# A change to a kernel

A Trainium2 kernel in raw Bass. Each change is traced through the code before it is run; then its result is given, and at the end why.

## The inputs

From the reference program:

~~~python
D_MODEL = 1024
BATCH = 1
SEQ = 1024
DEPTH = 2
DEC_BATCH = 8
DEC_SEQ = 1
PAST_LEN = 4096
PAGE_SIZE = 128
N_AB = (DEPTH + 1) // 2
N_C = DEPTH // 2
SB_HEADS = 8
SB_HEAD_DIM = 64
SB_WIDTH = SB_HEADS * SB_HEAD_DIM
SB_BLOCK = 128
SB_LOGIT_BIAS_INIT = -8.0
GDN_HEADS = 4
GDN_DK = 128
GDN_DV = 128
GDN_WIDTH = GDN_HEADS * GDN_DV
GDN_CONV_DIM = GDN_HEADS * (2 * GDN_DK + GDN_DV)
CONV_W = 4
GDN_CHUNK = 64
AB_SIZES = (SB_WIDTH, SB_WIDTH, SB_WIDTH, SB_WIDTH, GDN_CONV_DIM, GDN_WIDTH, GDN_HEADS, GDN_HEADS)
AB_IN = 4 * SB_WIDTH + GDN_CONV_DIM + GDN_WIDTH + 2 * GDN_HEADS
AB_OUT = SB_WIDTH + GDN_WIDTH
RET_HEADS = 4
RET_DK = D_MODEL // RET_HEADS
RET_DV = 2 * D_MODEL // RET_HEADS
RET_WIDTH = RET_HEADS * RET_DV
RET_CHUNK = 128
ROPE_BASE = 10000.0
C_SIZES = (RET_HEADS * RET_DK, RET_HEADS * RET_DK, RET_WIDTH, RET_WIDTH)
C_IN = 2 * RET_HEADS * RET_DK + 2 * RET_WIDTH
MEM_LEN = 256
XA_HEADS = 4
XA_HEAD_DIM = D_MODEL // XA_HEADS
NORM_EPS = 1e-6
~~~

The reference program's inputs, by name, type and shape:

~~~text
x_prompt: float32 [1, 1024, 1024]
x_sample: float32 [8, 1, 1024]
mem_prompt: float32 [1, 256, 1024]
cache_sb_k: float32 [1, 320, 128, 8, 64]
cache_sb_v: float32 [1, 320, 128, 8, 64]
state_gdn: float32 [1, 8, 4, 128, 128]
state_gdn_conv: float32 [1, 8, 3, 1536]
state_ret: float32 [1, 8, 4, 256, 512]
cache_mem_k: float32 [2, 8, 256, 4, 256]
cache_mem_v: float32 [2, 8, 256, 4, 256]
page_table: int32 [8, 32]
norm_mix_g: float32 [2, 1024]
norm_xa_g: float32 [2, 1024]
w_in_ab: float32 [1, 1024, 4104]
sb_logit_bias: float32 [1, 8]
conv_w_gdn: float32 [1, 4, 1536]
gdn_a_log: float32 [1, 4]
gdn_dt_bias: float32 [1, 4]
gdn_norm_g: float32 [1, 128]
w_out_ab: float32 [1, 1024, 1024]
w_in_c: float32 [1, 1024, 6144]
ret_norm_g: float32 [1, 512]
w_out_c: float32 [1, 2048, 1024]
xa_wq: float32 [2, 1024, 1024]
xa_wk: float32 [2, 1024, 1024]
xa_wv: float32 [2, 1024, 1024]
xa_wo: float32 [2, 1024, 1024]
norm_final_g: float32 [1024]
~~~

## The kernel

This version passes the check below. Parts that the changes do not touch are left out, as marked.

~~~python
import concourse.bass as bass
import numpy as np
from concourse import mybir
from contextlib import ExitStack
from dataclasses import dataclass
D = 1024
T = 1024
S = 8
NT = T + S
MEM = 256
PAST_PAGES = 32
PAGE = 128
N_PHYS = 320
SBH, SBD = 8, 64
GH = 4
# ... lines 16 to 21 left out
NCK = T // CHUNK
EPS = 1e-6
CLIP = 40.0
GDN_SCALE = 128 ** -0.5
AB_Q, AB_K, AB_GATES, AB_V, AB_QKV = 0, 4, 8, 9, 13
# ... lines 27 to 86 left out
    def semaphore(self, name):
        s = self.nc.alloc_semaphore(name)
        self.used = (*self.used, s)
        return s
# ... lines 91 to 114 left out
    def recycle(self, most=100):
        if len(self.used) > most:
            self.nc.all_engine_barrier()
            self.nc.clear_and_free_semaphores(list(self.used))
            self.nc.all_engine_barrier()
            self.used = ()
# ... lines 121 to 145 left out
    nc, ALU, AF, f32, ps = k.nc, k.ALU, k.AF, k.f32, k.ps
    assert n_tiles % 2 == 0
    with ExitStack() as ctx:
        def sem(name):
            return [k.semaphore(k.name(f"{name}{u}")) for u in range(2)]
        raw, loaded, seen = k.raw, k.raw_in, list(k.raw_n)
        stage = ctx.enter_context(nc.sbuf_tensor(k.name("stage"), [128, 2, NT], f32))
        hi_done, lo_done, mm_done, evac_done, stored = (sem(n) for n in ("w_hi_done", "w_lo_done", "mm_done", "evac_done",
                                                                        "stored"))
        def acc(u):
            return ps[:, 3 * u:3 * u + NCH, 0:CH]
        block = ctx.enter_context(nc.Block())
# ... lines 158 to 179 left out
        def _(pool):
            beside(pool, stored)
        @block.vector
        def _(dve):
            def body(i, first, us):
                for u in us:
                    dve.wait_ge(loaded[u], 16 * (i + 1) + 16 * seen[u])
                    if not first:
                        dve.wait_ge(mm_done[u], i)
                    dve.tensor_copy(w_hi[:, u, :], raw[:, u, :]).then_inc(hi_done[u], 1)
                    dve.wait_ge(hi_done[u], i + 1)
                    dve.tensor_tensor(w_lo[:, u, :], raw[:, u, :], w_hi[:, u, :].bitcast(f32),
                                      ALU.subtract).then_inc(lo_done[u], 1)
            seq(dve, n_tiles, body)
        @block.scalar
        def _(act):
            def evacuate(i, u, first, func):
                act.wait_ge(mm_done[u], i + 1)
                if not first:
                    act.wait_ge(stored[u], 16 * i)
                act.activation(stage[:, u, :].rearrange("p (c n) -> p c n", c=NCH), acc(u), func).then_inc(evac_done[u], 1)
            done = 0
            for tiles, func in funcs:
                pairs = (done + tiles) // 2
                if done == 0:
                    for u in range(2):
                        evacuate(0, u, True, func)
                with act.Fori(max(done // 2, 1), pairs) as i:
                    for u in range(2):
                        evacuate(i, u, False, func)
                done += tiles
        @block.tensor
        def _(pe):
            def body(i, first, us):
                for u in us:
                    pe.wait_ge(lo_done[u], i + 1)
                    if not first:
                        pe.wait_ge(evac_done[u], i)
                    for c in range(NCH):
                        for kt in range(KT):
                            o, a, b = ps[:, 3 * u + c, 0:CH], kt * 128, kt * 128 + 128
                            h, l = hi[:, kt, c * CH:c * CH + CH], lo[:, kt, c * CH:c * CH + CH]
                            pe.matmul(o, w_hi[:, u, a:b], h, start=(kt == 0), stop=False)
                            pe.matmul(o, w_hi[:, u, a:b], l, start=False, stop=False)
                            last = pe.matmul(o, w_lo[:, u, a:b], h, start=False, stop=(kt == KT - 1))
                    last.then_inc(mm_done[u], 1)
            seq(pe, n_tiles, body)
# ... lines 227 to 235 left out
def chain(k, passes, hi, lo, final=None, ready=False, next_weights=None, then=None):
    k.recycle()
    nc, ALU, AF, f32, f32r, ps = k.nc, k.ALU, k.AF, k.f32, k.f32r, k.ps
# ... lines 239 to 241 left out
    N = PASS * len(passes)
# ... lines 243 to 250 left out
    with ExitStack() as ctx:
        def sb(name, shape, dt=f32):
            return ctx.enter_context(nc.sbuf_tensor(k.name(name), shape, dt))
        def sem(name):
            return k.semaphore(k.name(name))
        raw, loaded, w_seen = k.raw, k.raw_in, list(k.raw_n)
# ... lines 257 to 262 left out
        stored = [sem(f"stored{u}") for u in range(4)]
# ... lines 264 to 298 left out
        block = ctx.enter_context(nc.Block())
# ... lines 300 to 406 left out
        def _(pool):
            for m in range(1, KT * len(passes)):
                split_low(pool, m).then_inc(lo_done, 1)
# ... lines 410 to 505 left out
def sb_prompt(k, ab, og, cache_k, cache_v, keep):
    k.recycle()
    nc, ALU, AF, f32, f32r, ps = k.nc, k.ALU, k.AF, k.f32, k.f32r, k.ps
# ... lines 509 to 517 left out
    pt, bias_all, qbc, pa, osT, raw, vt = keep.pt, keep.bias_all, keep.qbc, keep.a, keep.osT, keep.kq_raw, keep.vt
# ... lines 519 to 522 left out
        _, c, i = SB_STEPS[t % NS]
        return max(0, 128 * i - 512 * c)
    def top(t):
        _, c, i = SB_STEPS[t % NS]
# ... lines 527 to 532 left out
        p, u, _, _ = step(t)
        return bias_all[:, 2 * p + u:2 * p + u + 1]
    with ExitStack() as ctx:
        def sb(name, shape, dt=f32):
            return ctx.enter_context(nc.sbuf_tensor(k.name(name), shape, dt))
        def sem(name):
            return k.semaphore(k.name(name))
# ... lines 540 to 557 left out
        z_done, zc_done, e_done, l_done, sp_done = (sem(x) for x in ("z", "zc", "e", "l", "sp"))
        acc_done, sum_done, a_done, av_done, og_done, stored, zeroed = (
            sem(x) for x in ("acc", "sum", "a", "av", "og", "stored", "zeroed"))
# ... lines 561 to 565 left out
        block = ctx.enter_context(nc.Block())
# ... lines 567 to 887 left out
        def _(pool):
            pool.memset(zeros[:, :], 0.0).then_inc(zeroed, 1)
            pool.wait_ge(zeroed, 1)
            def later(t):
                n0 = n0_of(t)
                pool.wait_ge(sp_done, t + 1)
                if t >= 2:
                    pool.wait_ge(sum_done, t - 1)
                new, old, x = acc[:, t % 4], acc[:, (t - 2) % 4], sp_[:, t % 3]
                n1 = 512 if top(t) else n0_of(t - 2)
                if n0 < n1:
                    last_op = pool.tensor_tensor(new[:, n0:n0 + 128], x[:, n0:n0 + 128], zeros[:, :], ALU.add)
                if not top(t):
                    pool.wait_ge(acc_done, accs(t - 1))
                    last_op = pool.tensor_tensor(new[:, n1:512], old[:, n1:512], x[:, n1:512], ALU.add)
                last_op.then_inc(acc_done, 1)
            for t in range(NT_):
                if not last_block(t):
                    later(t)
HEAD_MEM, HEAD_Q = 32, 4
HEAD_ORDER = tuple(("mem", n) for n in range(24)) + tuple(("q", n) for n in range(HEAD_Q)) + tuple(
    ("mem", n) for n in range(24, HEAD_MEM))
def head(k, x_t, mem_t, tables, w_ab, w_mem, gains, g_col, hi, lo, ab, mem_kv, keep):
    k.recycle()
    nc, ALU, AF, f32, f32r, ps = k.nc, k.ALU, k.AF, k.f32, k.f32r, k.ps
    N = len(HEAD_ORDER)
    RAW, W, ST = 3, 3, 2
# ... lines 915 to 917 left out
    with ExitStack() as ctx:
        def sb(name, shape, dt=f32):
            return ctx.enter_context(nc.sbuf_tensor(k.name(name), shape, dt))
        def sem(name):
            return k.semaphore(k.name(name))
        x = sb("layer0_in", [128, KT, NT])
        mem, m_hi, m_lo = keep.qbc[:, :, 0:MEM], sb("mem_hi", [128, KT, MEM], f32r), sb("mem_lo", [128, KT, MEM], f32r)
        raw = keep.kq_raw[:, :, :, :].rearrange("p u j n -> p (u j) n")
# ... lines 926 to 929 left out
        x_in = [sem(f"x_in{kt}") for kt in range(KT)]
        loaded = [sem(f"hd_loaded{u}") for u in range(RAW)]
# ... lines 932 to 936 left out
        block = ctx.enter_context(nc.Block())
# ... lines 938 to 1076 left out
TILES_A = 24
# ... lines 1078 to 1084 left out
def sample_buffers(k, ctx):
    nc, f32 = k.nc, k.f32
    def sb(name, shape, dt=f32):
        return ctx.enter_context(nc.sbuf_tensor(k.name(name), shape, dt))
# ... lines 1089 to 1100 left out
def weave(k, w_ab, hi, lo, ab, cache_k, cache_v, page_table, bias, keep):
    k.recycle(0)
    nc, ALU, AF, f32, f32r, ps = k.nc, k.ALU, k.AF, k.f32, k.f32r, k.ps
# ... lines 1104 to 1107 left out
    NE = AB_V - AB_K
    N = NE + TILES_A
    SUMB, CB, OB = 6, 6, 7
    pt, bias_all, qbc, a, osT = keep.pt, keep.bias_all, keep.qbc, keep.a, keep.osT
    with ExitStack() as ctx:
        def sb(name, shape, dt=f32):
            return ctx.enter_context(nc.sbuf_tensor(k.name(name), shape, dt))
        def sem(name):
            return k.semaphore(k.name(name))
        raw = sb("wv_raw", [128, 3, KT * 128])
# ... lines 1118 to 1125 left out
        loaded = [sem(f"w_loaded{n}") for n in range(3)]
        hi_done, lo_done, mm_done, evac_done = sem("w_hi"), sem("w_lo"), sem("mm"), sem("evac")
        stored = [sem(f"w_stored{n}") for n in range(2)]
# ... lines 1129 to 1133 left out
        block = ctx.enter_context(nc.Block())
# ... lines 1135 to 1155 left out
        def _(pool):
            pool.wait_ge(pt_in, 16)
            for s in range(NW):
                for j in range(NJ):
                    if NJ * s + j >= 2:
                        pool.wait_ge(pv_done, NJ * s + j - 1)
                    pages(pool, cache_v, vp, v_in, s, j)
# ... lines 1163 to 1204 left out
        def _(dve):
# ... lines 1206 to 1231 left out
            def sums(s):
# ... lines 1233 to 1279 left out
        def _(act):
            def q_copy(s):
                act.wait_ge(q_rows, s + 1)
                act.copy(qbc[:, s, :], ps[:, 6 + s % 2, :]).then_inc(q_copied, 1)
            def softplus(s):
                act.wait_ge(zc_done, s + 1)
                act.activation(zc[:, :], zc[:, :], AF.Exp).then_inc(e_done, 1)
                act.wait_ge(e_done, s + 1)
                act.activation(zc[:, :], zc[:, :], AF.Ln, bias=k.c("ones")[:, 0:1]).then_inc(l_done, 1)
            def weights(s):
# ... lines 1290 to 1292 left out
                act.activation(a[:, :], zc[:, :], AF.Exp).then_inc(a_done, 1)
            def column(s):
                act.wait_ge(col_done, s + 1)
                act.copy(osT[:, :, s:s + 1], ps[:, CB, W:W + 4].rearrange("p (f o) -> p f o", o=1)).then_inc(os_done, 1)
            def evacuate(n):
                act.wait_ge(mm_done, n + 1)
                if n >= 2:
                    act.wait_ge(stored[n % 2], 16 * (n // 2))
# ... lines 1301 to 1303 left out
                act.dma_start(ab[tile_of(n)], stage[:, n % 2, :]).then_inc(stored[n % 2], 16)
# ... lines 1305 to 1323 left out
            for u in range(2):
                act.wait_ge(stored[u], 16 * len(range(u, N, 2)))
        @block.tensor
        def _(pe):
            def rows(s):
                if s >= 2:
                    pe.wait_ge(q_copied, s - 1)
                for f in range(4):
                    last = pe.matmul(ps[:, 6 + s % 2, f * 128:f * 128 + 128],
                                     qs[:, f, s:s + 1].broadcast_to((128, 128)), k.c("ident"), start=True, stop=True)
                last.then_inc(q_rows, 1)
            def sums(s):
                pe.wait_ge(sp_done, s + 1)
# ... lines 1337 to 1378 left out
            for n in range(NE):
                for c in range(NCH):
                    chunk(n, c)
                if n < 3:
                    rows(2 + 2 * n)
                    rows(3 + 2 * n)
            pe.wait_ge(q_copied, S)
            sums(0)
            for s in range(NW):
                for j in range(NJ):
                    for unit in units_at(NJ * s + j):
                        chunk(NE + unit // NCH, unit % NCH)
                    if j == 0 and s >= 1:
                        columns(s - 1)
                    if j == NJ - 1:
# ... lines 1394 to 1404 stand in the diff
            return ctx.enter_context(nc.sbuf_tensor(k.name(name), shape, f32))
        def sem(name):
            return k.semaphore(k.name(name))
        x = sb("conv_x", [128, N, TAPS - 1 + NT])
        new, buf = sb("conv_new", [128, N, S]), sb("conv_buf", [128, N, S, TAPS - 1])
        w = sb("conv_w", [128, N, TAPS])
        diag = sb("taps", [128, GH, TAPS, 128])
        acc = sb("conv_acc", [128, 2, T])
# ... lines 1413 to 1428 stand in the diff
        def conv_banks(i):
# ... lines 1430 to 1440 stand in the diff
            sp.wait_ge(tail_done, 1)
            sp.dma_start(conv_s.rearrange("t p s j -> p t s j"), tail[:, :, :, :]).then_inc(tail_stored, 16)
            sp.wait_ge(silu_v_done, GH)
            sp.wait_ge(silu_s_done, 1)
# ... lines 1445 to 1457 stand in the diff
                for j in range(TAPS):
                    last = pool.tensor_tensor(diag[:, i, j, :], k.c("ident"),
                                              w[:, NQK + i, j:j + 1].broadcast_to((128, 128)), ALU.mult)
# ... lines 1461 to 1466 stand in the diff
                pe.wait_ge(x_in[t // GROUP], 16)
                pe.wait_ge(diag_done, i + 1)
                if i >= 2:
                    pe.wait_ge(silu_v_done, i - 1)
                for b in range(HALVES):
                    for j in range(TAPS):
# ... lines 1473 to 1480 stand in the diff
                    pe.wait_ge(log_done, t - 1)
                for c in range(NCH):
                    last = pe.matmul(sums(t)[:, c], k.c("ones"), x[:, t, c * CH:c * CH + CH], start=True, stop=True)
# ... lines 1484 to 1489 stand in the diff
                dve.wait_ge(small_in, 32)
                for j in range(TAPS):
                    src = buf[:, :, :, j] if j < TAPS - 1 else new[:, :, :]
                    ws = w[:, :, j:j + 1].broadcast_to((128, N, S))
                    if j == 0:
                        dve.tensor_tensor(acc_s[:, :, :], src, ws, ALU.mult).then_inc(chain_s, 1)
# ... lines 1496 to 1499 left out
                    dve.tensor_tensor(acc_s[:, :, :], acc_s[:, :, :], term[:, :, :], ALU.add).then_inc(chain_s, 1)
                dve.tensor_copy(tail[:, :, :, 0:TAPS - 2], buf[:, :, :, 1:TAPS - 1])
                dve.tensor_copy(tail[:, :, :, TAPS - 2], new[:, :, :]).then_inc(tail_done, 1)
            for t in range(NQK):
                dve.wait_ge(x_in[t // GROUP], 16)
                if t >= 2:
                    dve.wait_ge(silu_done, t - 1)
                a = acc[:, t % 2, :]
                dve.tensor_scalar(a, x[:, t, 0:T], w[:, t, 0:1], None, ALU.mult).then_inc(chain, 1)
                for j in range(1, TAPS):
# ... lines 1510 to 1528 stand in the diff
                if t == 1:
                    act.wait_ge(chain_s, 2 * TAPS - 1)
                    act.activation(y[:, :, T:NT], acc_s[:, :, :], AF.Silu).then_inc(silu_s_done, 1)
                    act.wait_ge(silu_s_done, 1)
                    square(0)
                if t:
                    square(t)
                if t % 2:
                    i = t // 2
# ... lines 1538 to 1543 stand in the diff
                act.wait_ge(ss_done, t + 1)
                if t >= 2:
                    act.wait_ge(y_done, t - 1)
# ... lines 1547 to 1553 stand in the diff
        def sb(name, shape):
            return ctx.enter_context(nc.sbuf_tensor(k.name(name), shape, f32))
        beta = sb("beta", [128, NCK + 1, GH])
# ... lines 1557 to 1680 stand in the diff
    assert NCK == 2 * GH
    NP = 2 * GH
    NI = NCK // 2
    LEVELS = 7
    with ExitStack() as ctx:
        def sb(name, shape):
            return ctx.enter_context(nc.sbuf_tensor(k.name(name), shape, f32))
        def sem(name):
            return k.semaphore(k.name(name))
# ... lines 1690 to 1695 left out
        loaded, v_in, clip_done, exp_done, dec_done = (sem(n) for n in ("loaded", "v_in", "clip", "exp", "dec"))
# ... lines 1697 to 1699 left out
        kt_done, vt_done, kbe_done, kd_done, vb_done, w_done, u_done, wc_done, uc_done, er_done, qe_done = (
# ... lines 1701 to 1703 left out
        se = sb("state_decayed", [128, GH, 128])
# ... lines 1705 to 1708 left out
        st = sb("sample_states", [128, GH, S, 128])
        qkv = sb("sample_qkv", [128, 3 * GH, S])
        kbs, vbs = sb("sample_k_scaled", [128, GH, S]), sb("sample_v_scaled", [128, GH, S])
        s_done, ws_done, vn_done, ds_done, se_done, o_done, p_stored = (
            sem(n) for n in ("s", "ws", "vn", "ds", "se", "o", "p_st"))
        sq_done, ss_done, log_done, r_done, y_done, out_done = (sem(n) for n in ("sq", "ss", "log", "r", "y", "out"))
        qkv_in, scaled_done, decayed, rows_done, st_done, so_done, st_stored = (
            sem(n) for n in ("qkv_in", "scaled", "decayed", "rows", "st", "so", "st_st"))
        st_in = [sem(f"st_in{h}") for h in range(GH)]
        out_stored, gate_in = ([sem(f"{n}{u}") for u in range(2)] for n in ("out_st", "gate_in"))
        ROWS_BANK = (6, 6, 0, 2)
# ... lines 1720 to 1726 left out
        def sums(c):
# ... lines 1728 to 1760 left out
        block = ctx.enter_context(nc.Block())
        @block.sync
        def _(sp):
# ... lines 1764 to 1769 left out
            def load_states(h):
                sp.dma_start(st[:, h], state_in[:, h].rearrange("s p n -> p s n")).then_inc(st_in[h], 16)
# ... lines 1772 to 1777 left out
            def store_states(h):
                sp.wait_ge(st_done, 2 * h + 2)
                sp.dma_start(state_s[:, h].rearrange("s p n -> p s n"), st[:, h]).then_inc(st_stored, 16)
# ... lines 1781 to 1783 left out
            sp.dma_start(qkv[:, :, :], conv[:, :, T:NT].rearrange("t p n -> p t n")).then_inc(qkv_in, 16)
# ... lines 1785 to 1825 left out
        def _(dve):
# ... lines 1827 to 1833 left out
                dve.tensor_tensor(dec[:, :, :], dec[:, :, :], mask(k.c("tri")), ALU.mult).then_inc(dec_done, 1)
# ... lines 1835 to 1842 left out
            def new_states(h):
                dve.wait_ge(rows_done, h + 1)
                dve.wait_ge(decayed, h + 1)
                for n in range(S):
                    rows = ps[:, ROWS_BANK[h] + n // 4, n % 4 * 128:n % 4 * 128 + 128]
# ... lines 1848 to 1904 left out
                            dve.tensor_tensor(t_[:, j, :], half_mask(k.c("ident")), m1[:, j, :],
                                              ALU.subtract).then_inc(t_done, 1)
# ... lines 1907 to 1916 left out
                            dve.tensor_tensor(tt[:, j, :], half_mask(k.c("ident")), half_bank(2, half),
                                              ALU.subtract).then_inc(tt_done, 1)
# ... lines 1919 to 2214 left out
def cross_attend(k, xq, kv, kv0, mem_k, mem_v, s0, og, layer):
    k.recycle()
    nc, ALU, AF, f32, ps = k.nc, k.ALU, k.AF, k.f32, k.ps
# ... lines 2218 to 2229 left out
    with ExitStack() as ctx:
        def sb(name, shape):
            return ctx.enter_context(nc.sbuf_tensor(k.name(name), shape, f32))
        def sem(name):
            return k.semaphore(k.name(name))
# ... lines 2235 to 2240 left out
        head_in, stored = ([sem(f"{n}{u}") for u in range(2)] for n in ("head_in", "stored"))
        (vt_done, v_done, s_done, mx_done, nmx_done, e_done, rs_done, p_done, t_done, pt_done, o_done, oc_done) = (
            sem(n) for n in ("vt", "v", "s", "mx", "nmx", "e", "rs", "p", "t", "pt", "o", "oc"))
# ... lines 2244 to 2260 left out
        block = ctx.enter_context(nc.Block())
# ... lines 2262 to 2344 left out
            def rows(s):
                if s == 0:
                    pe.wait_ge(q_in, 16)
                else:
                    pe.wait_ge(dot_done, s)
                for f in range(KT):
                    last = pe.matmul(ps[:, 6 + f // 4, f % 4 * 128:f % 4 * 128 + 128],
                                     qs[:, f, s:s + 1].broadcast_to((128, 128)), k.c("ident"), start=True, stop=True)
                last.then_inc(rows_done, 1)
# ... lines 2354 to 2515 left out
def first_rotation(k, pool, stored, cc, rope, tiles):
    cs, x, t, qk = tiles
    table, x_in, parts, rotated = (k.semaphore(k.name(n)) for n in ("table", "rot_in", "rot_products", "rotated"))
# ... lines 2519 to 2530 left out
def retention(k, cc, og, gains, ret_const, state_in, state_p, state_s, tiles):
    k.recycle(40)
    nc, ALU, AF, f32, ps = k.nc, k.ALU, k.AF, k.f32, k.ps
    G = RH * NCK
    DV = 4
    NV, NG, NSL = 3, 3, 2
# ... lines 2537 to 2549 left out
    with ExitStack() as ctx:
        def sb(name, shape, dt=f32):
            return ctx.enter_context(nc.sbuf_tensor(k.name(name), shape, dt))
        def sem(name):
            return k.semaphore(k.name(name))
# ... lines 2555 to 2569 left out
        sel = sb("rs_sel", [128, 2, S, 128], k.f32r)
# ... lines 2571 to 2582 left out
            sem(n) for n in ("rows", "scaled", "new", "so", "so_rows", "so_all", "so_copied"))
        zeroed, vr_done, vr_hi_done, vr_lo_done, sel_done, ks_done, qz_done = (
            sem(n) for n in ("zeroed", "vr", "vr_hi", "vr_lo", "sel", "ks", "qz"))
        x_in, parts, rotated = sem("rot_in"), sem("rot_products"), sem("rotated")
# ... lines 2587 to 2597 left out
        block = ctx.enter_context(nc.Block())
        @block.sync
        def _(sp):
# ... lines 2601 to 2606 left out
            def gates(g):
                h, c, cols = at(g)
                if g >= NG:
                    sp.wait_ge(gr_done, index["o", g - NG] + 1)
                sp.dma_start(gate[:, g % NG], cc[C_Z + 4 * h:C_Z + 4 * h + 4, :, cols].rearrange("t p n -> p t n")
                             ).then_inc(gate_in[g % NG], 16)
# ... lines 2613 to 2662 left out
        def _(pe):
# ... lines 2664 to 2670 left out
            def rows(g):
                h, c, cols = at(g)
                if g == 0:
                    pe.wait_ge(vr_hi_done, RH)
                    pe.wait_ge(vr_lo_done, RH)
                if c == 0:
                    pe.wait_ge(sel_done, h + 1)
                if g >= 1:
                    pe.wait_ge(new_done, 2 * g)
                pe.matmul(ps[:, 7, :], sel[:, h % 2, c, :], v_hi[:, :], start=True, stop=False)
                pe.matmul(ps[:, 7, :], sel[:, h % 2, c, :], v_lo[:, :], start=False, stop=True).then_inc(rows_done, 1)
# ... lines 2682 to 2894 left out
        def _(act):
# ... lines 2896 to 2943 left out
            for h in range(RH):
                a = 32 * h
                act.copy(v_hi[a:a + S, :], ps[a:a + S, 7, :]).then_inc(vr_hi_done, 1)
# ... lines 2947 to 2966 left out
        def _(pool):
            def scaled_gate(item):
                i, w = index[item], width(item)
                pool.wait_ge(r_done, i + 1)
                if item[0] == "o":
                    pool.wait_ge(gate_in[item[1] % NG], 16 * (item[1] // NG + 1))
# ... lines 2973 to 2979 left out
            def load(h, j):
# ... lines 2981 to 2984 left out
                pool.dma_start(x[:, :, :], cc[t0:t0 + 2].rearrange("t p n -> p t n")).then_inc(x_in, 16)
            load(1, 0)
            for g in range(G):
# ... lines 2988 to 2990 left out
                if h < RH:
                    for i in ROTATE_AT[g % NCK]:
# ... lines 2993 to 2997 left out
                        pool.wait_ge(x_in, 16 * (2 * h - 1 + i // 4))
# ... lines 2999 to 3015 left out
G_MIX, G_XA, G_FINAL, G_GDN, G_RET, G_W = 0, 16, 32, 40, 41, 45
def trunk_program(nc, ins, outs, upto=99):
# ... lines 3018 to 3022 left out
    def name(x):
        count[0] += 1
        return f"{x}_{count[0]}"
    k.name = name
    with ExitStack() as ctx:
        def scratch(n, shape):
            return nc.dram_tensor(n, shape, f32, kind="Internal").ap()
        ab = scratch("ab", (AB_TILES, 128, NT))
        cc = scratch("cc", (C_TILES, 128, NT))
        og = scratch("og", (16, 128, NT))
        xq = scratch("xq", (KT, 128, NT))
        conv = scratch("conv", (12, 128, NT))
        k.ps = ctx.enter_context(nc.psum_tensor("ps", [128, 8, 512], f32))
        consts = ctx.enter_context(nc.sbuf_tensor("consts_sb", [128, CONST_W], f32))
        sb_mask = ctx.enter_context(nc.sbuf_tensor("sb_mask_sb", [128, 128], f32))
        gains = ctx.enter_context(nc.sbuf_tensor("gains_sb", [128, G_W], f32))
# ... lines 3039 to 3045 left out
        with ExitStack() as stack:
            keep = sample_buffers(k, stack)
            a, b = halves(NT)
            with a as hi, b as lo:
                head(k, ins["x_t"], ins["mem_t"], ((gains[:, :], ins["gains"]), (consts[:, :], ins["consts"]),
                                                   (sb_mask[:, :], ins["sb_mask"])),
                     ins["w_ab"], ins["w_mem"], gains, G_MIX, hi, lo, ab, outs["mem_kv_t"], keep)
                weave(k, ins["w_ab"], hi, lo, ab, ins["cache_k"], ins["cache_v"], ins["page_table"], ins["sb_bias"], keep)
            sb_prompt(k, ab, og, ins["cache_k"], ins["cache_v"], keep)
        x = ctx.enter_context(nc.sbuf_tensor("residual", [128, KT, NT], f32))
        k.x, k.sumsq = x, ctx.enter_context(nc.sbuf_tensor("sumsq", [128, NT], f32))
        k.raw, k.raw_n = ctx.enter_context(nc.sbuf_tensor("w_raw", [128, 2, KT * 128], f32)), [0, 0]
        k.raw_in, k.cached_early = ([nc.alloc_semaphore(f"{n}{u}") for u in range(2)] for n in ("raw_in", "cached_early"))
        k.y_in, k.y_n = [nc.alloc_semaphore(f"in_raw{kt}") for kt in range(KT)], [0] * KT
# ... lines 3060 to 3067 stand in the diff
        if upto < 5:
            return
        k.y = ctx.enter_context(nc.sbuf_tensor("in_raw", [128, KT, CH], f32))
        with nc.sbuf_tensor("w_halves", [128, 2 * KT * KT * 128], k.f32r) as k.w_halves:
            pass
        k.w_words = ctx.enter_context(nc.sbuf_tensor("w_words", [128, 2 * KT * KT * 128], f32))
# ... lines 3074 to 3077 left out
        def queries(layer):
            return Pass(ins["w_xq"], KT * layer, norm=(gains, G_XA + KT * layer), out=xq)
        def attention_next(layer):
            return {"next_weights": (ins["w_xo"], KT * layer),
# ... lines 3082 to 3092 left out
        with a as hi, b as lo:
            chain(k, (attended(0), Pass(ins["w_c"], 0, norm=(gains, G_MIX + KT), out=cc)), hi, lo, ready=True,
                  next_weights=(ins["w_c"], KT))
# ... lines 3096 to 3119 left out
def kernel(**inputs):
# ... lines 3121 to 3124 left out
    ins = {n: nc.dram_tensor(f"in_{n}", arrays[n].shape, mybir.dt.from_np(arrays[n].dtype), kind="ExternalInput").ap()
           for n in INPUTS}
    outs = {n: nc.dram_tensor(f"out_{n}", shape, mybir.dt.float32, kind="ExternalOutput").ap()
# ... lines 3128 to 3132 left out
def layout(inputs):
# ... lines 3134 to 3137 left out
    gates = np.concatenate([ga, gb, np.zeros((D, 120), w.dtype)], axis=1)
# ... lines 3139 to 3153 left out
    cols = [i["norm_mix_g"].reshape(16, 128), i["norm_xa_g"].reshape(16, 128), i["norm_final_g"].reshape(8, 128),
            i["gdn_norm_g"].reshape(1, 128), i["ret_norm_g"].reshape(4, 128)]
# ... lines 3156 to 3169 left out
def unpack(got):
# ... lines 3171 to 3174 left out
    conv_s = got["conv_s"].reshape(1536, S, 3).transpose(1, 2, 0)[None]
# ... lines 3176 to 3183 left out
~~~

## The check

Each version is built for the chip and then run in the instruction-level simulator with its race detector on. The run must end, and the outputs must be finite and agree with the reference within bounds. A version can fail by a data race, a semaphore race, a deadlock, NaN or inf, wrong values, a read of memory that it has not written, or a refusal by the build. The simulator fills memory that was never written with NaN and refuses most reads of bytes that still belong to an earlier tile.

## Change 1, to the kernel above

~~~diff
--- before.py
+++ after.py
@@ -1394,11 +1394,10 @@
                         sums(s + 1)
                     values(s, j)
             columns(NW - 1)
-def gdn_front(k, ab, conv, conv_w, conv_buf, conv_s):
+def gdn_front(k, ab, conv, conv_w, conv_buf, conv_s, a_log, dt_bias, beta, cols, gs, gc_rows):
     k.recycle()
     nc, ALU, AF, f32, ps = k.nc, k.ALU, k.AF, k.f32, k.ps
     N, NQK, TAPS, GROUP = 3 * GH, 2 * GH, 4, 2
-    OUTS = 4
     HALVES = T // 512
     with ExitStack() as ctx:
         def sb(name, shape):
@@ -1413,16 +1412,35 @@
         term, acc_s = sb("conv_term", [128, N, S]), sb("conv_acc_s", [128, N, S])
         y = sb("silu", [128, N, NT])
         tail = sb("conv_tail", [128, N, S, TAPS - 1])
-        r, out = sb("l2_r", [128, 2, NT]), sb("l2_out", [128, OUTS, NT])
+        r = sb("l2_r", [128, 2, NT])
         x_in = [sem(f"x_in{g}") for g in range(N // GROUP)]
         w_in, small_in, zeroed, diag_done, chain, conv_done, pe_conv_done, chain_s, tail_done = (
             sem(n) for n in ("w_in", "small_in", "zeroed", "diag", "chain", "conv", "pe_conv", "chain_s", "tail"))
         silu_done, silu_v_done, silu_s_done, sq_done, ss_done, log_done, r_done, y_done, v_stored, tail_stored = (
             sem(n) for n in ("silu", "silu_v", "silu_s", "sq", "ss", "log", "r", "y", "v_st", "tail_st"))
-        stored = [sem(f"st{u}") for u in range(OUTS)]
+        stored = sem("st")
+        NG, NTT = NCK * GH, NCK + 1
+        raw = sb("gates_raw", [8, NT])
+        al, db = sb("a_log_rows", [128, GH]), sb("dt_rows", [128, GH])
+        gt = sb("gates", [128, NTT, 8])
+        gx, e, u, ln_u, rest, ru, g = (sb(n, [128, NTT, GH]) for n in ("sx", "se", "su", "sl", "sd", "sr", "sg"))
+        eg_s = sb("eg_s", [S, GH])
+        last_less = sb("last_less", [128, NG])
+        sel = sb("sel", [S, 2, GH, S])
+        (gates_in, rows_in, gt_zeroed, transposed, gt_done, gx_done, clip_done, e_done, u_done, ru_done, rest_done, rest2_done,
+         ln_done, log1p_done, sp_done, al_done, g_done, sums_done, row_done, row_copied, c0_done, c1_done, c2_done,
+         c3_done, c1b_done, beta_done, eg_done, sel_done, sel_sum, gs_done) = (
+            sem(n) for n in ("gates_in", "rows_in", "gt_zeroed", "transposed", "gt", "x", "clip", "e", "u", "ru", "rest", "rest2",
+                             "ln", "log1p", "sp", "al", "g", "sums", "row", "row_copied", "c0", "c1", "c2", "c3",
+                             "c1b", "beta", "eg", "sel", "sel_sum", "gs"))
+        rows = lambda v: v[:, None, :].broadcast_to((128, NTT, GH))
+        flat = lambda v: v[:, 0:NCK, :].rearrange("p t h -> p (t h)")
+        turned, g_sums, g_totals = ps[:, 7, 0:8 * NTT], ps[:, 7, 128:128 + NG], ps[:, 7, 192:192 + NG]
+        selected = ps[:, 7, 256:256 + 2 * GH * S]
+        ROWS_AT = ((0, 1, 2), (3, 4, 5), (6, 7), ())
         block = ctx.enter_context(nc.Block())
-        order = [g for pair in zip(range(NQK // GROUP), range(NQK // GROUP, N // GROUP)) for g in pair]
-        order += [g for g in range(N // GROUP) if g not in order]
+        order = [m for pair in zip(range(NQK // GROUP), range(NQK // GROUP, N // GROUP)) for m in pair]
+        order += [m for m in range(N // GROUP) if m not in order]
         def sums(t):
             b = 4 if t % 2 == 0 else 0
             return ps[:, b:b + NCH, 0:CH]
@@ -1430,11 +1448,14 @@
             return ps[:, 2 * (i % 2):2 * (i % 2) + HALVES, :]
         @block.sync
         def _(sp):
+            sp.dma_start(raw[:, :], ab[AB_GATES][0:8, :]).then_inc(gates_in, 16)
+            sp.dma_start(al[:, :], a_log.broadcast_to((128, GH))).then_inc(rows_in, 16)
+            sp.dma_start(db[:, :], dt_bias.broadcast_to((128, GH))).then_inc(rows_in, 16)
             sp.dma_start(w[:, :, :], conv_w).then_inc(w_in, 16)
-            for n, g in enumerate(order):
-                a = AB_QKV + GROUP * g
-                sp.dma_start(x[:, GROUP * g:GROUP * g + GROUP, TAPS - 1:TAPS - 1 + T],
-                             ab[a:a + GROUP, :, 0:T].rearrange("t p n -> p t n")).then_inc(x_in[g], 16)
+            for n, m in enumerate(order):
+                a = AB_QKV + GROUP * m
+                sp.dma_start(x[:, GROUP * m:GROUP * m + GROUP, TAPS - 1:TAPS - 1 + T],
+                             ab[a:a + GROUP, :, 0:T].rearrange("t p n -> p t n")).then_inc(x_in[m], 16)
                 if n == 2:
                     sp.dma_start(new[:, :, :], ab[AB_QKV:AB_QKV + N, :, T:NT].rearrange("t p n -> p t n")).then_inc(small_in, 16)
                     sp.dma_start(buf[:, :, :, :], conv_buf.rearrange("t p s j -> p t s j")).then_inc(small_in, 16)
@@ -1445,13 +1466,13 @@
             sp.dma_start(conv[NQK:N].rearrange("t p n -> p t n"), y[:, NQK:N, :]).then_inc(v_stored, 16)
             for t in range(NQK):
                 sp.wait_ge(y_done, t + 1)
-                sp.dma_start(conv[t], out[:, t % OUTS, :]).then_inc(stored[t % OUTS], 16)
-            for u in range(OUTS):
-                sp.wait_ge(stored[u], 16 * (NQK // OUTS))
+                sp.dma_start(conv[t], y[:, t, :]).then_inc(stored, 16)
+            sp.wait_ge(stored, 16 * NQK)
             sp.wait_ge(v_stored, 16)
             sp.wait_ge(tail_stored, 16)
         @block.gpsimd
         def _(pool):
+            pool.memset(gt[:, NCK, :], 0.0).then_inc(gt_zeroed, 1)
             pool.memset(x[:, :, 0:TAPS - 1], 0.0).then_inc(zeroed, 1)
             pool.wait_ge(w_in, 16)
             for i in range(GH):
@@ -1461,6 +1482,23 @@
                 last.then_inc(diag_done, 1)
         @block.tensor
         def _(pe):
+            def chunk_rows(n):
+                if n >= 3:
+                    pe.wait_ge(row_copied, n - 2)
+                for j in range(4):
+                    a = 4 * n + j
+                    last = pe.matmul(ps[:, 4 + n % 3, 128 * j:128 * j + 128],
+                                     g[:, a // GH, a % GH:a % GH + 1].broadcast_to((128, 128)), k.c("tri"),
+                                     start=True, stop=True)
+                last.then_inc(row_done, 1)
+            pe.wait_ge(gates_in, 16)
+            for t in range(NTT):
+                n = min(128, NT - 128 * t)
+                last = pe.transpose(turned[0:n, 8 * t:8 * t + 8], raw[:, 128 * t:128 * t + n], k.c("ident")[0:8, 0:8])
+            last.then_inc(transposed, 1)
+            pe.wait_ge(g_done, 1)
+            pe.matmul(g_sums, k.c("tri"), flat(g), start=True, stop=True)
+            pe.matmul(g_totals, k.c("ones"), flat(g), start=True, stop=True).then_inc(sums_done, 1)
             pe.wait_ge(zeroed, 1)
             for i in range(GH):
                 t = NQK + i
@@ -1473,8 +1511,15 @@
                         last = pe.matmul(ps[:, 2 * (i % 2) + b, :], diag[:, i, j, :], x[:, t, 512 * b + j:512 * b + j + 512],
                                          start=(j == 0), stop=(j == TAPS - 1))
                 last.then_inc(pe_conv_done, 1)
+                for n in ROWS_AT[i]:
+                    chunk_rows(n)
+            pe.wait_ge(sel_done, 2)
+            pe.matmul(selected, k.c("ones")[0:S, :], sel[:, :, :, :].rearrange("s a h t -> s (a h t)"),
+                      start=True, stop=True).then_inc(sel_sum, 1)
             for t in range(NQK):
                 pe.wait_ge(sq_done, t + 1)
+                if t == 0:
+                    pe.wait_ge(row_copied, NG // 4)
                 if t == 1:
                     pe.wait_ge(silu_v_done, GH)
                 if t >= 2:
@@ -1484,6 +1529,47 @@
                 last.then_inc(ss_done, 1)
         @block.vector
         def _(dve):
+            def gates():
+                dve.wait_ge(transposed, 1)
+                dve.wait_ge(gt_zeroed, 1)
+                dve.tensor_copy(gt[:, 0:NCK, :], turned[:, 0:8 * NCK].rearrange("p (t h) -> p t h", h=8)).then_inc(gt_done, 1)
+                dve.tensor_copy(gt[0:S, NCK, :], turned[0:S, 8 * NCK:8 * NCK + 8]).then_inc(gt_done, 1)
+                dve.wait_ge(gt_done, 2)
+                dve.wait_ge(rows_in, 32)
+                dve.tensor_tensor(gx[:, :, :], gt[:, :, 0:GH], rows(db), ALU.add).then_inc(gx_done, 1)
+                dve.wait_ge(gx_done, 1)
+                dve.tensor_scalar(e[:, :, :], gx[:, :, :], CLIP, None, ALU.min).then_inc(clip_done, 1)
+                dve.wait_ge(e_done, 1)
+                dve.tensor_scalar(u[:, :, :], e[:, :, :], 1.0, None, ALU.add).then_inc(u_done, 1)
+                dve.wait_ge(u_done, 1)
+                dve.scalar_tensor_tensor(rest[:, :, :], u[:, :, :], -1.0, e[:, :, :], ALU.add, ALU.subtract).then_inc(rest_done, 1)
+                dve.reciprocal(ru[:, :, :], u[:, :, :]).then_inc(ru_done, 1)
+                dve.wait_ge(rest_done, 1)
+                dve.wait_ge(ru_done, 1)
+                dve.tensor_tensor(rest[:, :, :], rest[:, :, :], ru[:, :, :], ALU.mult).then_inc(rest2_done, 1)
+                dve.wait_ge(rest2_done, 1)
+                dve.wait_ge(ln_done, 1)
+                dve.tensor_tensor(ln_u[:, :, :], ln_u[:, :, :], rest[:, :, :], ALU.subtract).then_inc(log1p_done, 1)
+                dve.wait_ge(log1p_done, 1)
+                dve.tensor_tensor(gx[:, :, :], gx[:, :, :], ln_u[:, :, :], ALU.max).then_inc(sp_done, 1)
+                dve.wait_ge(sp_done, 1)
+                dve.wait_ge(al_done, 1)
+                dve.scalar_tensor_tensor(g[:, :, :], gx[:, :, :], -1.0, rows(al), ALU.mult, ALU.mult).then_inc(g_done, 1)
+            def chunk_sums():
+                dve.wait_ge(sums_done, 1)
+                dve.tensor_copy(cols[:, 0, :], g_sums).then_inc(c0_done, 1)
+                dve.wait_ge(c0_done, 1)
+                dve.tensor_tensor(last_less[:, :], g_totals, cols[:, 0, :], ALU.subtract).then_inc(c2_done, 1)
+            def sample_gates():
+                dve.wait_ge(eg_done, 1)
+                dve.wait_ge(beta_done, 1)
+                eye = k.c("ident")[0:S, None, 0:S].broadcast_to((S, GH, S))
+                dve.tensor_tensor(sel[:, 0], eye, eg_s[:, :, None].broadcast_to((S, GH, S)), ALU.mult).then_inc(sel_done, 1)
+                dve.tensor_tensor(sel[:, 1], eye, beta[0:S, NCK, :, None].broadcast_to((S, GH, S)),
+                                  ALU.mult).then_inc(sel_done, 1)
+                dve.wait_ge(c1_done, 1)
+                dve.tensor_tensor(cols[:, 1, :], cols[:, 1, :], flat(beta), ALU.mult).then_inc(c1b_done, 1)
+            gates()
             dve.wait_ge(zeroed, 1)
             dve.wait_ge(w_in, 16)
             def samples():
@@ -1510,19 +1596,40 @@
                     dve.wait_ge(chain, (TAPS - 1) * t + j)
                     dve.scalar_tensor_tensor(a, x[:, t, j:j + T], w[:, t, j:j + 1], a, ALU.mult,
                                              ALU.add).then_inc(chain if j < TAPS - 1 else conv_done, 1)
+                if t == 0:
+                    chunk_sums()
                 if t == 1:
                     samples()
+                if t == 2:
+                    sample_gates()
+            dve.wait_ge(sel_sum, 1)
+            dve.tensor_copy(gs[:, :, :], selected.rearrange("p (a n) -> p a n", a=2)).then_inc(gs_done, 1)
             for t in range(NQK):
                 dve.wait_ge(r_done, t + 1)
-                if t >= OUTS:
-                    dve.wait_ge(stored[t % OUTS], 16 * (t // OUTS))
-                dve.scalar_tensor_tensor(out[:, t % OUTS, :], y[:, t, :], GDN_SCALE if t < GH else 1.0, r[:, t % 2, :],
+                dve.scalar_tensor_tensor(y[:, t, :], y[:, t, :], GDN_SCALE if t < GH else 1.0, r[:, t % 2, :],
                                          ALU.mult, ALU.mult).then_inc(y_done, 1)
         @block.scalar
         def _(act):
             def square(t):
                 act.wait_ge(silu_done, t + 1)
                 act.activation(x[:, t, 0:NT], y[:, t, :], AF.Square).then_inc(sq_done, 1)
+            act.preload_act_table_set("natural_log_exp_and_others")
+            act.wait_ge(rows_in, 32)
+            act.activation(al[:, :], al[:, :], AF.Exp).then_inc(al_done, 1)
+            act.wait_ge(clip_done, 1)
+            act.activation(e[:, :, :], e[:, :, :], AF.Exp).then_inc(e_done, 1)
+            act.wait_ge(u_done, 1)
+            act.activation(ln_u[:, :, :], u[:, :, :], AF.Ln).then_inc(ln_done, 1)
+            act.wait_ge(g_done, 1)
+            act.activation(eg_s[:, :], g[0:S, NCK, :], AF.Exp).then_inc(eg_done, 1)
+            act.wait_ge(sums_done, 1)
+            act.activation(cols[:, 3, :], g_totals, AF.Exp).then_inc(c3_done, 1)
+            act.wait_ge(c0_done, 1)
+            act.activation(cols[:, 1, :], cols[:, 0, :], AF.Exp).then_inc(c1_done, 1)
+            act.wait_ge(c2_done, 1)
+            act.activation(cols[:, 2, :], last_less[:, :], AF.Exp).then_inc(c3_done, 1)
+            act.wait_ge(gt_done, 2)
+            act.activation(beta[:, :, :], gt[:, :, GH:8], AF.Sigmoid).then_inc(beta_done, 1)
             for t in range(NQK):
                 act.wait_ge(conv_done, t + 1)
                 act.activation(y[:, t, 0:T], acc[:, t % 2, :], AF.Silu).then_inc(silu_done, 1)
@@ -1538,6 +1645,10 @@
                     act.wait_ge(pe_conv_done, i + 1)
                     act.activation(y[:, NQK + i, 0:T].rearrange("p (b n) -> p b n", b=HALVES), conv_banks(i),
                                    AF.Silu).then_inc(silu_v_done, 1)
+                    for n in ROWS_AT[i]:
+                        act.wait_ge(row_done, n + 1)
+                        act.copy(gc_rows[:, 4 * n:4 * n + 4, :].rearrange("p a n -> p (a n)"),
+                                 ps[:, 4 + n % 3, :]).then_inc(row_copied, 1)
             act.preload_act_table_set("natural_log_exp_and_others")
             for t in range(NQK):
                 rr = r[:, t % 2, :]
@@ -1547,7 +1658,7 @@
                 act.activation(rr.rearrange("p (c n) -> p c n", c=NCH), sums(t), AF.Ln, bias=k.c("eps")).then_inc(log_done, 1)
                 act.wait_ge(log_done, t + 1)
                 act.activation(rr, rr, AF.Exp, scale=-0.5).then_inc(r_done, 1)
-def gdn(k, ab, conv, og, gains, a_log, dt_bias, state_in, state_p, state_s, copies, next_weights):
+def gdn(k, ab, conv, conv_ends, og, gains, a_log, dt_bias, state_in, state_p, state_s, copies, next_weights):
     nc, ALU, AF, f32, ps = k.nc, k.ALU, k.AF, k.f32, k.ps
     NG = NCK * GH
     with ExitStack() as ctx:
@@ -1557,124 +1668,8 @@
         cols = sb("cols", [128, 4, NG])
         gs = sb("gs", [128, 2, GH * S])
         with nc.sbuf_tensor(k.name("gc_rows"), [128, NG, 128], f32) as gc_rows:
-            gdn_gates(k, ab, a_log, dt_bias, beta, cols, gs, gc_rows)
+            gdn_front(k, ab, conv, *conv_ends, a_log, dt_bias, beta, cols, gs, gc_rows)
             gdn_delta(k, conv, og, gains, ab, beta, cols, gs, gc_rows, state_in, state_p, state_s, copies, next_weights)
-def gdn_gates(k, ab, a_log, dt_bias, beta, cols, gs, gc_rows):
-    k.recycle()
-    nc, ALU, AF, f32, ps = k.nc, k.ALU, k.AF, k.f32, k.ps
-    NG, NTT = NCK * GH, NCK + 1
-    with ExitStack() as ctx:
-        def sb(name, shape):
-            return ctx.enter_context(nc.sbuf_tensor(k.name(name), shape, f32))
-        def sem(name):
-            return k.semaphore(k.name(name))
-        raw = sb("gates_raw", [8, NT])
-        al, db = sb("a_log_rows", [128, GH]), sb("dt_rows", [128, GH])
-        gt = sb("gates", [128, NTT, 8])
-        x, e, u, ln_u, rest, ru, g = (sb(n, [128, NTT, GH]) for n in ("sx", "se", "su", "sl", "sd", "sr", "sg"))
-        eg_s = sb("eg_s", [S, GH])
-        last_less = sb("last_less", [128, NG])
-        sel = sb("sel", [S, 2, GH, S])
-        (gates_in, loaded, zeroed, transposed, gt_done, x_done, clip_done, e_done, u_done, ru_done, rest_done, rest2_done,
-         ln_done, log1p_done, sp_done, al_done, g_done, sums_done, row_done, row_copied, c0_done, c1_done, c2_done,
-         c3_done, c1b_done, beta_done, eg_done, sel_done, sel_sum, gs_done) = (
-            sem(n) for n in ("gates_in", "loaded", "zeroed", "transposed", "gt", "x", "clip", "e", "u", "ru", "rest", "rest2",
-                             "ln", "log1p", "sp", "al", "g", "sums", "row", "row_copied", "c0", "c1", "c2", "c3",
-                             "c1b", "beta", "eg", "sel", "sel_sum", "gs"))
-        block = ctx.enter_context(nc.Block())
-        rows = lambda v: v[:, None, :].broadcast_to((128, NTT, GH))
-        flat = lambda v: v[:, 0:NCK, :].rearrange("p t h -> p (t h)")
-        @block.sync
-        def _(sp):
-            sp.dma_start(raw[:, :], ab[AB_GATES][0:8, :]).then_inc(gates_in, 16)
-            sp.dma_start(al[:, :], a_log.broadcast_to((128, GH))).then_inc(loaded, 16)
-            sp.dma_start(db[:, :], dt_bias.broadcast_to((128, GH))).then_inc(loaded, 16)
-        @block.gpsimd
-        def _(pool):
-            pool.memset(gt[:, NCK, :], 0.0).then_inc(zeroed, 1)
-        @block.tensor
-        def _(pe):
-            pe.wait_ge(gates_in, 16)
-            for t in range(NTT):
-                n = min(128, NT - 128 * t)
-                last = pe.transpose(ps[0:n, 0, 8 * t:8 * t + 8], raw[:, 128 * t:128 * t + n], k.c("ident")[0:8, 0:8])
-            last.then_inc(transposed, 1)
-            pe.wait_ge(g_done, 1)
-            pe.matmul(ps[:, 1, 0:NG], k.c("tri"), flat(g), start=True, stop=True)
-            pe.matmul(ps[:, 2, 0:NG], k.c("ones"), flat(g), start=True, stop=True).then_inc(sums_done, 1)
-            for n in range(NG):
-                if n >= 16 and n % 4 == 0:
-                    pe.wait_ge(row_copied, n // 4 - 3)
-                last = pe.matmul(ps[:, 4 + n // 4 % 4, n % 4 * 128:n % 4 * 128 + 128],
-                                 g[:, n // GH, n % GH:n % GH + 1].broadcast_to((128, 128)), k.c("tri"),
-                                 start=True, stop=True)
-                if n % 4 == 3:
-                    last.then_inc(row_done, 1)
-            pe.wait_ge(sel_done, 2)
-            pe.matmul(ps[:, 3, 0:2 * GH * S], k.c("ones")[0:S, :], sel[:, :, :, :].rearrange("s a h t -> s (a h t)"),
-                      start=True, stop=True).then_inc(sel_sum, 1)
-        @block.vector
-        def _(dve):
-            dve.wait_ge(transposed, 1)
-            dve.wait_ge(zeroed, 1)
-            dve.tensor_copy(gt[:, 0:NCK, :], ps[:, 0, 0:8 * NCK].rearrange("p (t h) -> p t h", h=8)).then_inc(gt_done, 1)
-            dve.tensor_copy(gt[0:S, NCK, :], ps[0:S, 0, 8 * NCK:8 * NCK + 8]).then_inc(gt_done, 1)
-            dve.wait_ge(gt_done, 2)
-            dve.wait_ge(loaded, 32)
-            dve.tensor_tensor(x[:, :, :], gt[:, :, 0:GH], rows(db), ALU.add).then_inc(x_done, 1)
-            dve.wait_ge(x_done, 1)
-            dve.tensor_scalar(e[:, :, :], x[:, :, :], CLIP, None, ALU.min).then_inc(clip_done, 1)
-            dve.wait_ge(e_done, 1)
-            dve.tensor_scalar(u[:, :, :], e[:, :, :], 1.0, None, ALU.add).then_inc(u_done, 1)
-            dve.wait_ge(u_done, 1)
-            dve.scalar_tensor_tensor(rest[:, :, :], u[:, :, :], -1.0, e[:, :, :], ALU.add, ALU.subtract).then_inc(rest_done, 1)
-            dve.reciprocal(ru[:, :, :], u[:, :, :]).then_inc(ru_done, 1)
-            dve.wait_ge(rest_done, 1)
-            dve.wait_ge(ru_done, 1)
-            dve.tensor_tensor(rest[:, :, :], rest[:, :, :], ru[:, :, :], ALU.mult).then_inc(rest2_done, 1)
-            dve.wait_ge(rest2_done, 1)
-            dve.wait_ge(ln_done, 1)
-            dve.tensor_tensor(ln_u[:, :, :], ln_u[:, :, :], rest[:, :, :], ALU.subtract).then_inc(log1p_done, 1)
-            dve.wait_ge(log1p_done, 1)
-            dve.tensor_tensor(x[:, :, :], x[:, :, :], ln_u[:, :, :], ALU.max).then_inc(sp_done, 1)
-            dve.wait_ge(sp_done, 1)
-            dve.wait_ge(al_done, 1)
-            dve.scalar_tensor_tensor(g[:, :, :], x[:, :, :], -1.0, rows(al), ALU.mult, ALU.mult).then_inc(g_done, 1)
-            dve.wait_ge(sums_done, 1)
-            dve.tensor_copy(cols[:, 0, :], ps[:, 1, 0:NG]).then_inc(c0_done, 1)
-            dve.wait_ge(c0_done, 1)
-            dve.tensor_tensor(last_less[:, :], ps[:, 2, 0:NG], cols[:, 0, :], ALU.subtract).then_inc(c2_done, 1)
-            dve.wait_ge(eg_done, 1)
-            dve.wait_ge(beta_done, 1)
-            eye = k.c("ident")[0:S, None, 0:S].broadcast_to((S, GH, S))
-            dve.tensor_tensor(sel[:, 0], eye, eg_s[:, :, None].broadcast_to((S, GH, S)), ALU.mult).then_inc(sel_done, 1)
-            dve.tensor_tensor(sel[:, 1], eye, beta[0:S, NCK, :, None].broadcast_to((S, GH, S)),
-                              ALU.mult).then_inc(sel_done, 1)
-            dve.wait_ge(c1_done, 1)
-            dve.tensor_tensor(cols[:, 1, :], cols[:, 1, :], flat(beta), ALU.mult).then_inc(c1b_done, 1)
-            dve.wait_ge(sel_sum, 1)
-            dve.tensor_copy(gs[:, :, :], ps[:, 3, 0:2 * GH * S].rearrange("p (a n) -> p a n", a=2)).then_inc(gs_done, 1)
-        @block.scalar
-        def _(act):
-            act.wait_ge(loaded, 32)
-            act.activation(al[:, :], al[:, :], AF.Exp).then_inc(al_done, 1)
-            act.wait_ge(clip_done, 1)
-            act.activation(e[:, :, :], e[:, :, :], AF.Exp).then_inc(e_done, 1)
-            act.wait_ge(u_done, 1)
-            act.activation(ln_u[:, :, :], u[:, :, :], AF.Ln).then_inc(ln_done, 1)
-            act.wait_ge(gt_done, 2)
-            act.activation(beta[:, :, :], gt[:, :, GH:8], AF.Sigmoid).then_inc(beta_done, 1)
-            act.wait_ge(g_done, 1)
-            act.activation(eg_s[:, :], g[0:S, NCK, :], AF.Exp).then_inc(eg_done, 1)
-            act.wait_ge(c0_done, 1)
-            act.activation(cols[:, 1, :], cols[:, 0, :], AF.Exp).then_inc(c1_done, 1)
-            act.wait_ge(c2_done, 1)
-            act.activation(cols[:, 2, :], last_less[:, :], AF.Exp).then_inc(c3_done, 1)
-            act.activation(cols[:, 3, :], ps[:, 2, 0:NG], AF.Exp).then_inc(c3_done, 1)
-            for n in range(NG // 4):
-                act.wait_ge(row_done, n + 1)
-                act.copy(gc_rows[:, 4 * n:4 * n + 4, :].rearrange("p a n -> p (a n)"),
-                         ps[:, 4 + n % 4, :]).then_inc(row_copied, 1)
 def gdn_delta(k, conv, og, gains, ab, beta, cols, gs, gc_rows, state_in, state_p, state_s, copies, next_weights):
     k.recycle()
     nc, ALU, AF, f32, ps = k.nc, k.ALU, k.AF, k.f32, k.ps
@@ -3060,8 +3055,7 @@
         k.head0_in = nc.alloc_semaphore("head0_in")
         if upto < 4:
             return
-        gdn_front(k, ab, conv, ins["conv_w"], ins["gdn_conv"], outs["conv_s"])
-        gdn(k, ab, conv, og, gains, ins["a_log"], ins["dt_bias"], ins["gdn_state"], outs["gdn_p"], outs["gdn_s"], [
+        gdn(k, ab, conv, (ins["conv_w"], ins["gdn_conv"], outs["conv_s"]), og, gains, ins["a_log"], ins["dt_bias"], ins["gdn_state"], outs["gdn_p"], outs["gdn_s"], [
             (x[:, :, :], ins["x_t"].rearrange("t p n -> p t n")),
             (outs["sb_k_t"], ab[AB_K:AB_K + 4]), (outs["sb_v_t"], ab[AB_V:AB_V + 4]),
             (outs["conv_p"], ab[AB_QKV:AB_QKV + 12, :, T - 3:T])], (ins["w_oab"], 0))
~~~

### Trace

1. Hunks in order.
- Signature and buffers: `gdn_front` takes gate arguments, `out` goes, `stored` becomes one semaphore, and gate tiles and 30 semaphores arrive. `turned`, `g_sums`, `g_totals`, `selected` all sit in PSUM bank 7.
- sync: three gate loads first, loop variable renamed `m`, stores read `y[:, t, :]`.
- gpsimd: `gt` memset.
- tensor: transposes, two sums, `chunk_rows` in banks 4 to 6, `selected`, and a `row_copied` wait at t == 0.
- vector: `gates`, `chunk_sums`, `sample_gates`, `gs` copy, in-place normalisation of `y`.
- scalar: gate activations, then row copies at odd t.
- `gdn` calls `gdn_front`; `gdn_gates` and its block are removed; the caller is adapted.

2. Sizes. `assert NCK == 2 * GH` gives NCK = 8, so NG = 32, NTT = 9. `turned` is columns 0 to 71, `g_sums` 128 to 159, `g_totals` 192 to 223, `selected` 256 to 319. All fit 512 columns and are disjoint. `ROWS_AT` names 0 to 7, which is NG // 4 = 8 groups.

3. Space. `out` frees 4*1032*4 = 16512 bytes. Added are `gc_rows` 16384, `raw` 4128 and roughly 2.6 KB of small tiles, a growth near 6.6 KB. The front then totals about 150.7 KB, with printed residents (`residual`, `sumsq`, `w_raw`, mask, gains) near 46 KB. CONST_W is left out, so the exact sum cannot be formed; about 16 KB remains for the constants under 208 KiB. Semaphores: about 56 in the front on top of at most 100 kept by `recycle`, below the 256 on the core, of which some are reserved.

4. Can PE, ACT and DVE block each other in the gate preamble? PE waits `gates_in`, transposes, then waits `g_done`. DVE `gates()` needs `transposed`, `gt_zeroed` (Pool's first instruction), `rows_in` 32, then ACT's `e_done`, `ln_done`, `al_done`. ACT gives these in the order al, e, ln_u, each waiting only on `rows_in`, `clip_done`, `u_done`. No cycle.

5. Does ACT's wait on `c0_done` hold back DVE? `chunk_sums()` runs after the t = 0 convolution, which has no `silu_done` wait (only t >= 2). It needs `sums_done`, which PE gives before any convolution. At t = 2 DVE needs `silu_done` 1, which ACT gives once `c2_done` and beta are through. `sample_gates()` needs `eg_done`, `beta_done`, `c1_done`, all in ACT's preamble. This closes.

6. Row pipeline by hand. PE: conv 0, groups 0, 1, 2 into banks 4, 5, 6; conv 1; group 3 waits `row_copied` 1 and reuses bank 4. ACT at t = 1 waits `pe_conv_done` 1, then copies groups 0, 1, 2. PE conv 2 waits `silu_v_done` 1, met at t = 1. Group 5 waits 3, group 6 waits 4. ACT at t = 3 waits `pe_conv_done` 2, issued before group 3, then copies 3, 4, 5. At t = 5 groups 6 and 7 follow conv 2; group 7 waits `row_copied` 5, met at t = 3. Conv 3 waits `silu_v_done` 2. Every supplier is earlier than its consumer.

7. End of PE: `sel_done` 2 comes from DVE after t = 2. `sums(0)` takes banks 4 to 6 after `pe.wait_ge(row_copied, NG // 4)`, value 8, reached at ACT t = 5. `sums(1)` takes banks from 0 after `silu_v_done` 4. DVE's `sel_sum` wait sits after its convolution loop and before normalisation, and PE reaches `selected` without any `r_done` or `y_done`. No deadlock.

8. Is in-place `y` safe? `square(t)` reads `y[:, t, :]`, then `sq_done`, PE sums, `ss_done`, Ln, Exp, `r_done`, and only then DVE overwrites. Sample columns are written under `silu_s_done` before `square(0)`. The store waits `y_done` t + 1. The v store reads tiles 8 to 11, which DVE does not touch. The end wait 16 * 8 = 128 counts all eight stores, so partial mixing cannot pass it. Closed.

9. Reads before writes. `gt[:, NCK, :]` rows 8 to 127 come from the Pool memset, rows 0 to 7 from DVE after `gt_zeroed`. `beta` reads after `gt_done` 2. `last_less` has one PSUM operand and one SBUF operand. `sel` is filled on its 8 partitions by two instructions counted to 2. `cols[:, 1]` is multiplied after `c1_done` and `beta_done`. `gs`, `cols`, `gc_rows` are consumed in `gdn_delta`, a later block. GpSimd touches no PSUM.

10. PE writes to bank 7 against readers. The sums follow `g_done`, which depends through DVE's chain on `gt_done` 2, so `turned` has been read. `selected` follows `sel_done`; DVE's two reads feed `c0_done` and `c2_done`, and ACT waits `c2_done` before issuing beta, on which `sel` depends. ACT's `g_totals` read is earlier than beta in its strict FIFO queue. The fresh `start=True` groups in one bank have no open accumulation to disturb, since each is a single matmul.

11. Readers of bank 7 against one another. ACT does `act.wait_ge(sums_done, 1)` and reads `g_totals`; DVE does `dve.wait_ge(sums_done, 1)` and reads `g_sums`, then `g_totals`. Before, the ACT read followed `c2_done`; now it precedes the `c0_done` wait, so no semaphore orders the two reads. The Trainium skill's PSUM page says reads against reads of one bank and quadrant collide when simultaneous. DVE reaches its read only after four 1024-wide fp32 passes behind `w_in` and `x_in[0]`; ACT is idle before `sums_done` and reads 32 columns at once. The times lie far apart unless DVE's convolution ends before PE's two small matmuls. DVE starts that convolution after `g_done`, the same event that releases PE, so the gap is several microseconds. No bytes are written, so no value can change through the ordering alone. This stays the one formal hole: a detector that demands order between reads of a bank would object.

12. Forecast: waits close, counts match, and no write is unordered with a read. The riskiest access is ACT's early `g_totals` read beside DVE's `g_sums` read in bank 7; it is separated by DVE's `t == 0` placement of `chunk_sums()`, not by a semaphore. A pass is more likely, with a bank conflict the main alternative and space a small one.

Verdict before the run: it passes the check (chance of passing: 66 in 100).

### Result

The version failed with a data race.

~~~text
PsumBankConflict: PSUM bank conflict (core 0): DVE READ(ps) and the earlier Activation READ(ps) both use PSUM bank 7, partitions 0-31, and nothing orders them: the earlier instruction is Activation instruction #508 and engine DVE is only synchronized with Activation instructions through #506.
Prior Instruction I-15842 : ACT Activation wait:S[sums_238]>=1 out=[dt.float32@cols_167_set+96:[[128, 128], [1, 32]]] in=[dt.float32@ps_set+3776:[[4096, 128], [1, 32]], 0, 1, 0] func=ActivationFunctionType.Exp  update:S[c3_244]++1
Current Instruction I-15725 : DVE TensorCopy wait:S[sums_238]>=1 out=[dt.float32@cols_167_set:[[128, 128], [1, 32]]] in=[dt.float32@ps_set+3712:[[4096, 128], [1, 32]]]  update:S[c0_241]++1
~~~

## Trying a fix

Step 11 found it: Activation #508 (I-15842) is the early `g_totals` read into `cols[:, 3, :]`, and DVE's I-15725 copies `g_sums` into `cols[:, 0, :]`. Both wait only for `sums_238`, in bank 7. The ACT read must follow `c2_done`, covering both DVE reads.

~~~diff
--- before.py
+++ after.py
@@ -1623,10 +1623,9 @@
             act.wait_ge(g_done, 1)
             act.activation(eg_s[:, :], g[0:S, NCK, :], AF.Exp).then_inc(eg_done, 1)
-            act.wait_ge(sums_done, 1)
-            act.activation(cols[:, 3, :], g_totals, AF.Exp).then_inc(c3_done, 1)
             act.wait_ge(c0_done, 1)
             act.activation(cols[:, 1, :], cols[:, 0, :], AF.Exp).then_inc(c1_done, 1)
             act.wait_ge(c2_done, 1)
             act.activation(cols[:, 2, :], last_less[:, :], AF.Exp).then_inc(c3_done, 1)
+            act.activation(cols[:, 3, :], g_totals, AF.Exp).then_inc(c3_done, 1)
             act.wait_ge(gt_done, 2)
             act.activation(beta[:, :, :], gt[:, :, GH:8], AF.Sigmoid).then_inc(beta_done, 1)
~~~

`c2_done` comes after both DVE reads, so the moved ACT read is ordered behind them. It still precedes the Sigmoid whose `beta_done` leads to `sel_done`, so PE's `selected` write and DVE's `gs` copy stay behind it. No wait is added and no count or space changes; `chunk_sums()` needs nothing from ACT's later work. The remaining risk is a separate fault that this stop hid, most likely in a left-out part. Chance of passing: 88 in 100.

The patched version passed the check.

The run confirms that with the totals read behind `c2_done` the version passes the whole check; it was not run on a chip. The patch cures the fault by a real order and gives up only ACT's read ahead of the `c0_done` wait. "The ACT read must follow `c2_done`" is too strong: DVE waiting for ACT's read before `chunk_sums()` would also order the pair. DVE's later read of `g_totals` into `last_less` was unordered with the ACT read too, and the same move orders it.

## Why change 1 failed

The rule, from the Trainium skill's PSUM page and the check, goes by bank and quadrant, so disjoint columns do not help and reads against reads count. Before the change the sums had banks 1 and 2, and ACT read the totals after `c2_done`. The page says simultaneous reads raise `PSUM_COLLISION` and mostly return wrong data. On a chip the four convolution instructions make a gap likely, not guaranteed.

The trace in hindsight. Step 11 found the exact pair and wrote that "no semaphore orders the two reads", then let a time estimate stand in for an order. "The times lie far apart" rests on assumed durations, while the check runs with a race detector. Its "No bytes are written, so no value can change through the ordering alone" is false for a chip: the PSUM page reports colliding readers getting other elements' values.

Step 12 repeats this: the placement of `chunk_sums()` delays DVE but makes it wait for no ACT increment after the read. Its test, that "no write is unordered with a read", leaves out the read pair that mattered. Comparing the added `act.wait_ge(sums_done, 1)` with the removed order, where `act.wait_ge(c2_done, 1)` preceded the `ps[:, 2, 0:NG]` read, shows the lost wait. The space doubt in step 3 did not materialise: the patched version was built and passed.

To carry over. When a change packs results from separate PSUM banks into one bank, or moves a read ahead of a wait, check that a semaphore or an all-engine barrier orders every pair of accesses by different engines to that bank and quadrant, reads against reads included. An estimated time gap does not count as an order.
